# A change to a kernel

A Trainium2 kernel in raw Bass. Each change is traced through the code before it is run; then its result is given, and at the end why.

## The inputs

From the reference program:

~~~python
D_MODEL = 1024
BATCH = 1
SEQ = 512
DEPTH = 1
CHUNK = 64
Q_BLOCK = 128
N_MEM = 256
HEAD_DIM = 64
A_HEADS = 4
A_QK_DIM = HEAD_DIM
A_V_DIM = 2 * HEAD_DIM
B_HEADS = 8
B_DIM = HEAD_DIM
B_LEFT_CHUNKS = 8
B_BAND = B_LEFT_CHUNKS + 1
REL_CLIP = 128
C_HEADS = 4
C_DIM = 128
D_FF = 2816
ROPE_THETA = 10000.0
EPS = 1e-6
NEG = -1e30
N_BRANCH = 3
A_Q = A_HEADS * 2 * A_QK_DIM
A_V = A_HEADS * A_V_DIM
B_W = B_HEADS * B_DIM
C_W = C_HEADS * C_DIM
BRANCH_W = 512
IN_COLS = 2 * A_Q + A_V + 3 * B_W + C_W
_first_inputs = first_inputs
_narrow_inputs = first_inputs
MEM_LEN = 256
NSA_HEADS = 16
NSA_KV_GROUPS = 4
NSA_HPG = NSA_HEADS // NSA_KV_GROUPS
CMP_LEN = 32
CMP_STRIDE = 16
CMP_HIDDEN = 256
SEL_BLOCK = 64
SEL_TOPK = 8
WINDOW = 512
ROPE_THETA_2 = 500000.0
ROPE_DIM = HEAD_DIM // 4
RNN_WIDTH = D_MODEL
RNN_BLOCKS = 16
RNN_BLOCK_DIM = RNN_WIDTH // RNN_BLOCKS
CONV_WIDTH = 4
RGLRU_C = 8.0
XATTN_HEADS = 4
XATTN_WIDTH = XATTN_HEADS * HEAD_DIM
D_FF_2 = 4 * D_MODEL
def setup_inputs(seed=0):
    out = dict(first_inputs(seed))
    for name, value in second_inputs(seed + 1).items():
        if name != "x":
            out[name + "_2"] = value
    return out
def setup_inputs(seed=0):
    import zlib
    import numpy as np
    out = dict(_drawn_inputs(seed))
    spreads = {}
    factors = {'mem_2': 8.0,
     'g_mix_2': 8.0,
     'w_in_2': 8.0,
     'cmp_pos_k_2': 8.0,
     'cmp_pos_v_2': 64.0,
     'w_cmp_k1_2': 8.0,
     'w_cmp_k2_2': 8.0,
     'w_cmp_v1_2': 8.0,
     'w_cmp_v2_2': 8.0,
     'conv_w_2': 64.0,
     'conv_b_2': 64.0,
     'w_rg_a_2': 64.0,
     'b_rg_a_2': 64.0,
     'w_rg_i_2': 64.0,
     'b_rg_i_2': 64.0,
     'rg_lambda_2': 64.0,
     'g_mem_2': 8.0,
     'w_mem_kv_2': 8.0,
     'w_xo_2': 8.0,
     'w_o_2': 8.0,
     'g_mlp_2': 64.0,
     'g_final_2': 8.062,
     'w_up_2': 6.456,
     'w_down_2': 5.896}
    for name, (base, spread) in spreads.items():
        noise = np.random.default_rng([zlib.crc32(name.encode()), seed]).standard_normal(out[name].shape)
        drawn = base * np.exp(spread * noise) if base else spread * noise
        out[name] = __import__('jax').numpy.asarray(drawn.astype(out[name].dtype))
    for name, factor in factors.items():
        out[name] = (out[name] * factor).astype(out[name].dtype)
    return out
~~~

## The kernel

This version passes the check below. Parts that the changes do not touch are left out, as marked.

~~~python
import math
from contextlib import ExitStack
import numpy as np
import concourse.bass as bass
from concourse import mybir
F32 = mybir.dt.float32
F32R = mybir.dt.float32r
ACT = mybir.ActivationFunctionType
ALU = mybir.AluOpType
AX = mybir.AxisListType
P = 128
T = 512
TT = T // P
D = 1024
DC = D // P
MEM = 256
# ... lines 17 to 52 left out
        at, n = CST_COLS[name]
# ... lines 54 to 81 left out
def build(nc, a, out):
    ctx = ExitStack()
    with ctx:
        sem = lambda name: ctx.enter_context(nc.semaphore(name))
# ... lines 86 to 104 left out
        hH = place("hH", [P, DC, T], F32R)
        hL = place("hL", [P, DC, T], F32R)
        wraw = [place(f"wraw{s}", [P, 2048]) for s in range(2)]
        whi = [place(f"whi{s}", [P, 2048], F32R) for s in range(2)]
        wlo = [place(f"wlo{s}", [P, 2048], F32R) for s in range(2)]
        mk_at = top[0]
        mkT = place("mkT", [P, 4, MEM])
# ... lines 112 to 128 left out
        oas = place("oas", [P, 3, 4, TT])
# ... lines 130 to 138 left out
        oa_junk = place("oa_junk", [P, T], at=S_at + 10240)
        def C(name):
# ... lines 141 to 145 left out
        ident = C("ident")
        rb_at = CST_COLS["cosA"][0]
        Rb = cst[:, rb_at:rb_at + T]
# ... lines 149 to 162 left out
        oT = place("oT", [P, 12, T])
# ... lines 164 to 171 left out
        QT = place("QT", [P, 4, T])
        KT = place("KT", [P, 4, T])
# ... lines 174 to 186 left out
        kcv = place("kcv", [P, 4, T])
# ... lines 188 to 212 left out
        kT2 = place("kT2", [P, 4, T])
# ... lines 214 to 217 left out
        ngT = place("ngT", [48, T], at=S_at)
        qx = place("qx", [P, 2, T])
# ... lines 220 to 229 left out
        ps = [ctx.enter_context(nc.psum_tensor(f"ps{b}", [P, T], F32)) for b in range(8)]
# ... lines 231 to 234 left out
        w_lo = [sem(f"w_lo{s}") for s in range(2)]
        slot0_used = sem("slot0_used")
        mm_full = [sem(f"mm_full{b}") for b in range(8)]
        mm_free = [sem(f"mm_free{b}") for b in range(8)]
# ... lines 239 to 245 left out
        turn_full, turn_free = sem("turn_full"), sem("turn_free")
        def rows(w):
            return w.rearrange("(c p) n -> p c n", p=P)
        def cols_of(w, base, step, n=256):
            return lambda i: rows(w)[:, :, bass.ds(i * step + base, n)]
        stages = {}
        count = {"k": 0, "b": [0] * 8, "s0": 0}
        def stage(name, its, src, shp, banks, rel):
            stages[name] = dict(its=its, src=src, shp=shp, k0=count["k"], m0=list(count["b"]), rel=rel,
                                s0=count["s0"], name=name)
            count["k"] += its
            for b in banks:
                count["b"][b] += its
            if rel[0] is None:
                count["s0"] += its
# ... lines 261 to 273 left out
        W2 = a["w_in_2"][0]
# ... lines 275 to 280 left out
        for n in range(3):
            wb = a["w_branch"][0, n]
            stage(f"gate{n}", 4, [cols_of(a["w_gate"][0], 1024 * n, 256), cols_of(wb, 0, 256)],
# ... lines 284 to 286 left out
        quad_stage("kc", 1, W2, 1024)
        quad_stage("gr", 2, W2, 3632)
        quad_stage("xr", 2, W2, 2608)
        quad_stage("m1", 2, W2, 4912 + 1024)
# ... lines 291 to 297 stand in the diff
        quad_stage("wo2", 2, a["w_o_2"][0], 0)
        for half in range(2):
            quad_stage(f"mu{half}", 4, a["w_up_2"][0], 2048 * half)
# ... lines 301 to 318 left out
        G0, at = {}, 0
# ... lines 320 to 322 left out
        PREP, ta, ca = {}, 0, 0
# ... lines 324 to 328 left out
        red0, at = {}, 0
# ... lines 330 to 343 left out
        lam_sum, lam_exp, y_done, y1_done, y2_done, merged = (sem(x) for x in ("lam_sum", "lam_exp", "y_done", "y1_done", "y2_done", "merged"))
# ... lines 345 to 348 left out
        attn_at = {}
# ... lines 350 to 355 left out
        s_full, s_taken, s_masked, s_exp, s_norm = (sem(x) for x in ("s_full", "s_taken", "s_masked", "s_exp", "s_norm"))
        t_full, t_free, pv_done, o_free = (sem(x) for x in ("t_full", "t_free", "pv_done", "o_free"))
        bias_ready, pair_ready = sem("bias_ready"), sem("pair_ready")
        oa_sq, oa_sd, oa_ready = (sem(x) for x in ("oa_sq", "oa_sd", "oa_ready"))
        S_RING, T_RING, PV_RING, O_RING = 4, 2, 3, 2
# ... lines 361 to 366 left out
        def _(sp):
# ... lines 368 to 375 left out
            for S in stages.values():
                def body(i, S=S):
                    for s in range(2):
                        if S["k0"]:
                            sp.wait_ge(w_lo[s], i + S["k0"])
# ... lines 381 to 396 left out
        def _(pool):
# ... lines 398 to 404 left out
            for h in range(8 + 2):
                if h >= 2:
                    b = bias4[(h - 2) % 4]
                    if h < 6:
                        pool.wait_ge(o_free, O_RING + attn_at["B"]["O0"])
                    else:
                        pool.wait_ge(s_masked, attn_at["B"]["S0"] + 8 * ((h - 4) // 2))
                    pool.wait_ge(bias_in[h % 2], 16 * (h // 2))
                    pool.tensor_tensor(b[:, :], bias_raw[:, h % 2, :], C("mask_chunk"), ALU.add).then_inc(bias_ready, 1)
# ... lines 414 to 446 left out
            pool.wait_ge(y1_done, DC)
# ... lines 448 to 451 left out
            pool.wait_ge(pv_done, PV_RING + attn_at["X"]["M0"])
# ... lines 453 to 456 left out
        class Order:
            def __init__(self, eng, sem_):
                self.eng, self.sem, self.n, self.i, self.per = eng, sem_, 0, None, 0
# ... lines 460 to 476 left out
        def full(S, b, i):
            return i + (S["m0"][b] + 1)
        def free_before(S, b, i):
            return i + (S["m0"][b] + 1)
        def free_after(S, b, i):
            return i + (S["m0"][b] + 2)
        def act_split(act, S, s, i):
            if S["name"] == LAST and isinstance(i, int) and i == S["its"] - 1:
                return
            act.wait_ge(w_raw[s], i * 16 + 16 * (S["k0"] + 2))
            if S["rel"][s] is None:
                act.wait_ge(slot0_used, i + (S["s0"] + 1))
            else:
                act.wait_ge(mm_full[S["rel"][s]], full(S, S["rel"][s], i))
            act.activation(whi[s][:, :], wraw[s][:, :], ACT.Copy).then_inc(w_hi[s], 1)
        def dve_split(dve, S, s, i):
            if S["name"] == LAST and isinstance(i, int) and i == S["its"] - 1:
                return
            dve.wait_ge(w_hi[s], i + (S["k0"] + 2))
            dve.tensor_tensor(wlo[s][:, :], wraw[s][:, :], f32(whi[s][:, :]), ALU.subtract).then_inc(w_lo[s], 1)
# ... lines 497 to 507 left out
        def lag_of(kind):
            return 4 if kind in "ANX" else 3
        def width(kind, m, qt):
            if m == "c":
                return 4 * NC32
            return MEM if kind in ("C", "X") else P * (qt + 1)
        def turned(kind, t):
            return kind != "A" or t % 2 == 1
        def turn_no(kind, t):
            return t // 2 if kind == "A" else t
        def last_of_map(kind, t):
            if kind == "A":
                return t // 8 if t % 8 == 7 else None
            if kind == "C":
                return t // 4 if t % 4 == 3 else None
            if kind == "N":
                return t // 4 * 2 + t % 2 if t % 4 >= 2 else None
            return t // 2 if t % 2 == 1 else None
        class Step:
            def __init__(self, name, i, t, k):
                A = attn_at[name]
                self.name, self.kind, self.i, self.k = name, name[0], i, k
                kind = self.kind
                self.h, self.m, self.qt = step_of(kind, t)
                self.first = t == 0
                self.s = i * A["n"] + A["S0"] + t
                self.bank, self.c = ps[4 + self.s % 4], self.s % 4
                ring = Sm[0:4] + Sm[5:6] if kind == "B" else Sm[0:lag_of(kind) + 2]
                self.Sm = ring[k % len(ring)]
                self.n = width(kind, self.m, self.qt)
                self.turned = turned(kind, t)
                self.u = i * A["turns"] + A["T0"] + turn_no(kind, t)
                self.tbank = ps[self.u % 2]
                apart = 2 if kind == "N" else 1
                ends = [x for x in range(t, A["n"], apart) if last_of_map(kind, x) is not None]
                self.map = last_of_map(kind, ends[0])
                self.ends_map = ends[0] == t
                self.M = i * A["maps"] + A["M0"] + self.map
                group = self.map if kind in ("A", "C") else self.map % 2 if kind == "N" else 0
                self.g = group
                self.G = i * A["groups"] + A["O0"] + group
                self.obank = ps[2 + self.G % 2]
                place_ = self.map // 2 if kind == "N" else 0 if kind in ("A", "C") else self.map
                self.starts_group = place_ == 0
                self.ends_group = place_ == {"N": 8, "B": 3, "X": 3}.get(kind, 0)
            def pt(self):
                if not paired(self.kind):
                    return PT[self.M % 2]
                if self.m == "c":
                    return PTc[2 * self.g:2 * self.g + 2]
                ring = PTr if self.kind == "B" else PTr2
                return [ring[:, self.M % 4, h, :] for h in range(2)]
            def pt_free(self):
                return self.M + PV_RING - (3 if paired(self.kind) else 1)
# ... lines 562 to 571 stand in the diff
                    for q in range(TT):
                        mm = pe.matmul(e.bank[:, q * NC32:(q + 1) * NC32], q_of(e, q), k_of(e, NC32), start=True, stop=True)
# ... lines 574 to 580 stand in the diff
                    for q in range(TT):
                        mm = pe.transpose(e.tbank[0:NC32, q * P:(q + 1) * P], e.Sm[:, q * NC32:(q + 1) * NC32], ident)
                else:
                    for kc in range(e.n // P):
                        mm = pe.transpose(e.tbank[:, kc * P:(kc + 1) * P], e.Sm[:, kc * P:(kc + 1) * P], ident)
                mm.then_inc(t_full, 1)
            def values(e):
                pe.wait_ge(t_free, e.u + T_RING + 1)
                if e.starts_group:
                    pe.wait_ge(o_free, e.G + 1)
                v_of(e, e.pt(), e.obank).then_inc(pv_done, 1)
            for slot in range(0, len(seq) + lag, 2):
                for s in (slot, slot + 1):
                    if s <= last:
# ... lines 595 to 601 stand in the diff
        def act_attention(act, names, o_to):
            seq, lag = steps(names)
            last = len(seq) - 1
            for slot in range(len(seq) + lag - 1):
                if slot <= last:
                    e = seq[slot]
# ... lines 608 to 610 left out
                    else:
# ... lines 612 to 614 left out
                        act.activation(e.Sm[:, 0:e.n], e.Sm[:, 0:e.n], ACT.Exp, bias=st[:, 8 + e.c:9 + e.c],
                                       scale=-1.0, accum_out=st[:, 12 + e.c:13 + e.c]).then_inc(s_exp, 1)
# ... lines 617 to 629 left out
                        dst = dst[:, 0:nk, e.qt * P:(e.qt + 1) * P]
                    act.activation(dst, src, ACT.Copy).then_inc(t_free, 1)
                for te in ((t - 4, t - 3, t - 2, t - 1, t) if t == last else (t - 4,)):
                    if te < 0 or not (seq[te].ends_map and seq[te].ends_group):
# ... lines 634 to 647 stand in the diff
            last = len(seq) - 1
            for slot in range(len(seq) + 1):
                if slot <= last:
                    e = seq[slot]
                    s_, n = e.Sm, e.n
                    dve.wait_ge(s_full, e.s + 1)
                    if e.m == "c":
                        order(dve.tensor_tensor(s_[:, 0:n], e.bank[:, 0:n], C("mask_cmp"), ALU.add))
                        v = s_[:, 0:n].rearrange("p (q k) -> p q k", q=TT)
                        order(dve.tensor_reduce(st[:, 32:36], v, AX.X, ALU.max))
# ... lines 658 to 696 left out
        def attention_over(eng, name):
            A = attn_at[name]
            eng.wait_ge(t_free, T_RING + A["T0"] + A["its"] * A["turns"])
            eng.wait_ge(o_free, O_RING + A["O0"] + A["its"] * A["groups"])
        def mm3(pe, o, lh, ll, rh, rl, start, stop):
            pe.matmul(o, lh, rh, start=start, stop=False)
            pe.matmul(o, lh, rl, start=False, stop=False)
            return pe.matmul(o, ll, rh, start=False, stop=stop)
        def pe_cols(pe, S, banks, rh, rl, ready, n=T, fresh=False, between={}):
            def body(i, chunks_outside=False):
                for s in range(2):
                    nk, nc_ = S["shp"][s]
                    pe.wait_ge(w_lo[s], i + (S["k0"] + 1))
# ... lines 710 to 713 left out
                    if chunks_outside and s == 0:
                        for b in banks[s]:
                            pe.wait_ge(mm_free[b], free_before(S, b, i))
                        for kc in range(nk):
                            ready(pe, s, kc)
                            for g, b in enumerate(banks[s]):
                                mm = product(g, b, kc)
                                if kc == nk - 1:
                                    mm.then_inc(mm_full[b], 1)
# ... lines 723 to 725 left out
                    for g, b in enumerate(banks[s]):
                        pe.wait_ge(mm_free[b], free_before(S, b, i))
# ... lines 728 to 731 left out
                        mm.then_inc(mm_full[b], 1)
# ... lines 733 to 744 left out
        def pe_toks(pe, S, i, lh, ll, ready, tiles=TT, fresh=False, between={}):
            for s in range(2):
                pe.wait_ge(w_lo[s], i + (S["k0"] + 1))
                outside = fresh and s == 0
                for n in range(4 * tiles):
                    k, t = (n // tiles, n % tiles) if outside else (n % 4, n // 4)
                    if s == 0 and k == 0:
                        pe.wait_ge(mm_free[t], free_before(S, t, i))
# ... lines 753 to 758 left out
                    if kc == 7:
                        mm.then_inc(mm_full[t], 1)
# ... lines 761 to 775 left out
        def pe_spread(pe, n, bank):
            pe.wait_ge(diag_ready, n)
            pe.matmul(ps[bank][:, :], ones[:, :], diag[:, :, :].rearrange("p a b -> p (a b)"), start=True, stop=True).then_inc(rr_full, 1)
# ... lines 779 to 786 left out
        def pe_turn(pe, name, cols, nchunks, tiles=TT, src=None):
            t0, c0 = PREP[name]
            if name == "m2":
                pe.wait_ge(mm_free[1], free_after(stages["m2"], 1, 0))
# ... lines 791 to 794 left out
            for c in range(nchunks):
                if c0 + c >= 4:
                    pe.wait_ge(turn_free, c0 + c - 3)
# ... lines 798 to 805 stand in the diff
                if s == 0 or kc >= 4:
                    pe.wait_ge(h_lo, 8 * j + kc + 1)
            return ready
# ... lines 809 to 828 left out
        def pv_a(e, src, ob):
# ... lines 830 to 841 left out
        def pv_b(e, src, ob):
            return pv_pair(ob, e.map, e.map + 1, lambda h, kc: Vt[:, kc, e.i * P + HD * h:e.i * P + HD * h + HD], src)
        def pv_c(e, src, ob):
# ... lines 845 to 848 left out
        def pv_nx(e, src, ob):
# ... lines 850 to 859 left out
        def rows_of(n):
            return slice(HD * n, HD * n + HD)
        def toks(q):
            return slice(q * P, (q + 1) * P)
# ... lines 864 to 893 left out
        def _(pe):
# ... lines 895 to 923 left out
            pe.wait_ge(turn_free, 6)
            pe_norm(pe, "ffn1")
            pe_ffn(pe, 1, "ffn1")
            pe_toks(pe, stages["aq"], 0, hH, hL, hset_ready("mix"), fresh=True,
                    between={("chunk", 2): lambda: pe_sums(pe, "mix")})
            pe_spread(pe, NORM["mix"] + 1, 5)
            pe_toks(pe, stages["ak"], 0, hH, hL, no_wait)
# ... lines 931 to 939 stand in the diff
            pe_toks(pe, stages["bk"], 0, hH, hL, no_wait)
# ... lines 941 to 953 stand in the diff
                    if s == 1:
                        pe_.wait_ge(o_lo, 4 * n + kc + 1)
                pe_cols(pe, stages[f"gate{n}"], QUAD,
                        lambda i, s, kc, n=n: hH[:, kc, :] if s == 0 else oH[n % 2][:, kc, :],
                        lambda i, s, kc, n=n: hL[:, kc, :] if s == 0 else oL[n % 2][:, kc, :], ready)
# ... lines 959 to 970 left out
            pe_cols(pe, stages["m1"], QUAD, hh, hl, no_wait)
            for n in range(2):
                pe_toks(pe, stages["q"], n, hH, hL, no_wait)
                if n:
                    pe_turn(pe, "q0", k2_cols, 4)
            pe_toks(pe, stages["ksv"], 0, hH, hL, no_wait)
            pe_turn(pe, "q1", k2_cols, 4)
# ... lines 978 to 1002 stand in the diff
                return q2[rows_of(e.h // 2), 4 * int(e.name[1]) + 2 * e.i + e.h % 2, toks(q)]
            def k_of(e, n):
                if e.kind == "X":
# ... lines 1006 to 1012 stand in the diff
            for s in range(2):
                pe.wait_ge(w_lo[s], S["k0"] + 1)
                for g in range(4):
                    b = 4 * s + g
                    pe.wait_ge(mm_free[b], free_before(S, b, 0))
                    for kc in range(2):
                        pe.wait_ge(ox_lo, kc + 1)
                        at = kc * 512 + g * P
                        mm = mm3(pe, ps[b][:, :], whi[s][:, at:at + P], wlo[s][:, at:at + P], oxH[:, kc, :], oxL[:, kc, :], kc == 0, kc == 1)
                    mm.then_inc(mm_full[b], 1)
# ... lines 1023 to 1042 left out
        def act_hset(act, name, src_ready, src):
            j = HSET[name]
            for c in range(DC):
                src_ready(c)
                act.activation(hH[:, c, :], src(c), ACT.Copy).then_inc(h_hi, 1)
# ... lines 1048 to 1055 left out
        def act_hi(act, name, c):
            act.activation(hH[:, c, :], xT[:, c, :], ACT.Copy, scale=gain_of(name, c)).then_inc(h_hi, 1)
        def act_sq(act, j, c, i=0):
            act.wait_ge(sq_used, i * 2 + (8 * j + c + 1))
            act.activation(sqb[c % 2][:, :], xT[:, i * 2 + c, :], ACT.Square).then_inc(sq_ready, 1)
        def act_ffn_up(act, n, half):
            S = stages[f"up{n}{half}"]
            g0 = G0[f"{n}{half}"]
            def body(i):
                for g in range(2):
                    if n == 2:
                        act.wait_ge(mm_free[g], free_after(S, g, i))
                        act.activation(act_t[g][:, :], act_t[g][:, :], ACT.Silu).then_inc(silu_done, 1)
                    else:
                        act.wait_ge(mm_full[g], full(S, g, i))
                        act.wait_ge(mm_free[2 + g], free_before(S, 2 + g, i))
                        act.activation(act_t[g][:, :], ps[g][:, :], ACT.Silu).then_inc(mm_free[g], 1)
                act_split(act, S, 0, i)
                for g in range(2):
                    act.wait_ge(mm_free[2 + g], free_after(S, 2 + g, i))
# ... lines 1076 to 1078 left out
        def act_down(act, key, j=None, nxt=None):
            pair = j == NORM["final"]
            S = stages[key]
            def body(i):
                for s in range(2):
                    act_split(act, S, s, i)
                    if j is not None:
                        act.wait_ge(mm_free[2 * s], free_after(S, 2 * s, i))
                        if pair:
                            for m in range(2):
                                act.wait_ge(sq_used, i * 4 + (8 * j + 2 * s + m + 1))
                                gain = {"scale": vec[:, bass.ds(i * 2 + (VEC_COLS["final_norm"][0] + s), 1)]} if m else {}
                                act.activation(sqb[m][:, :], xT[:, i * 2 + s, :], ACT.Square, **gain).then_inc(sq_ready, 1)
# ... lines 1092 to 1100 left out
        def act_quad(act, name, evac, after=None):
            S = stages[name]
            def body(i):
                for b in range(4):
                    act.wait_ge(mm_full[b], full(S, b, i))
                    evac(i, b)
                    if b % 2 == 1:
                        act_split(act, S, b // 2, i)
                if after:
                    after(i)
            loop(act, S["its"], body)
        def act_tok_norm(act, name, tiles, heads, tkb):
# ... lines 1113 to 1118 left out
            for t in range(tiles):
                r = {} if name == "mk" else {"scale": st[:, 4 + t:5 + t]}
                act.wait_ge(mm_full[t], full(S, t, 0))
                if r0 + t >= 2:
                    act.wait_ge(tok_red, r0 + t - 1)
                act.activation(sqb[t % 2][:, :], ps[t][:, :], ACT.Square, **r).then_inc(tok_sq, 1)
# ... lines 1125 to 1133 left out
        def act_turned(act, name, n, dst, scale=1.0, w=T):
            _, c0 = PREP[name]
            for c in range(n):
                act.wait_ge(turn_full, c0 + c + 1)
                act.activation(dst(c), ps[4 + (c0 + c) % 4][:, 0:w], ACT.Copy, scale=scale).then_inc(turn_free, 1)
        def act_plain_toks(act, name, i, dst, tiles=TT, src=lambda t: ps[t][:, :], r_at=None):
            S = stages[name]
            for t in range(tiles):
                r = {} if r_at is None else {"scale": st[:, r_at + t:r_at + t + 1]}
                act.wait_ge(mm_full[t], full(S, t, i))
# ... lines 1144 to 1146 left out
        def _(act):
# ... lines 1148 to 1158 left out
            for s in range(2):
                act.wait_ge(w_raw[s], 16)
                act.activation(whi[s][:, :], wraw[s][:, :], ACT.Copy).then_inc(w_hi[s], 1)
# ... lines 1162 to 1174 left out
            for t in range(MT):
                act.wait_ge(mm_full[t], full(S, t, 0))
# ... lines 1177 to 1187 left out
            for n, name in enumerate(("aq", "ak")):
                act_split(act, stages[name], 0, 0)
                if n:
                    act_turned(act, "aq", 4, lambda c: QT[:, c, :])
                act_tok_norm(act, name, TT, 8, tk)
            act_split(act, stages["av"], 0, 0)
# ... lines 1194 to 1199 stand in the diff
                act_split(act, stages[name], 0, 0)
                if n:
                    act_turned(act, "bq", 4, lambda c: QT[:, c, :], gs[:, 1:2])
                act_tok_norm(act, name, TT, 8, tk)
                if n == 0:
                    act_turned(act, "oa", 4, lambda c: oT[:, c, :], gs[:, 0:1])
            act_split(act, stages["bv"], 0, 0)
            act_plain_toks(act, "bv", 0, lambda t: Vt[:, t, :], r_at=4)
            act_turned(act, "bk", 4, lambda c: KT[:, c, :], V("b_k"))
            act_attention(act, ["B"], lambda e: oT[:, e.i + 4, :])
# ... lines 1210 to 1213 left out
            def split_o(n):
                if n == 2:
                    act.wait_ge(mm_full[3], full(stages["gate0"], 3, 3))
                for c in range(4):
                    act.activation(oH[n % 2][:, c, :], oT[:, 4 * n + c, :], ACT.Copy).then_inc(o_hi, 1)
            act.wait_ge(o_free, O_RING + attn_at["C"]["O0"] + 4)
            act.wait_ge(turn_free, PREP["cq"][1] + 4)
            split_o(0)
            split_o(1)
            for n in range(3):
                S = stages[f"gate{n}"]
                def body(i, S=S, n=n):
                    for g in range(2):
                        act.wait_ge(mm_free[g], free_after(S, g, i))
# ... lines 1228 to 1238 left out
            def resid_evac(name, j, nxt):
                S = stages[name]
                def evac(i, b):
                    act.wait_ge(mm_free[b], free_after(S, b, i))
                    act.wait_ge(sq_used, 8 * j + 4 * i + b + 1)
                    act.activation(sqb[b % 2][:, :], xT[:, 4 * i + b, :], ACT.Square).then_inc(sq_ready, 1)
# ... lines 1245 to 1255 left out
            def g_evac(i, b):
                act.wait_ge(mm_free[b], free_after(stages["gr"], b, i))
# ... lines 1258 to 1284 left out
                act.activation(rg[:, c, :], rg[:, c, :], ACT.Tanh, scale=sp8[:, 7, c:c + 1]).then_inc(rg_t, 1)
            def gate_evac(name):
                def evac(i, b):
                    n = 4 * i + b
# ... lines 1289 to 1301 stand in the diff
                               src=lambda t: ps[t][:, :].rearrange("p (g j d) -> p g j d", g=2, j=4), r_at=76)
            for n, name in enumerate(("ksv", "kwv")):
                S = stages[name]
                act_split(act, S, 0, 0)
                if n == 0:
                    act_turned(act, "q1", 4, lambda c: q2[:, 4 + c, :], 0.125)
                for t in range(TT):
                    act.wait_ge(mm_full[t], full(S, t, 0))
                    r = st[:, 76 + t:77 + t]
                    act.activation(tk2[:, t, 256 * n:256 * n + 256], ps[t][:, 0:256], ACT.Copy, scale=r)
                    act.activation(v2[:, t, 256 * n:256 * n + 256], ps[t][:, 256:512], ACT.Copy, scale=r).then_inc(mm_free[t], 1)
# ... lines 1313 to 1325 stand in the diff
            act_quad(act, "m0", gate_evac("m0"))
            S = stages["xo"]
            for s in range(2):
                for g in range(4):
                    b = 4 * s + g
                    act.wait_ge(mm_full[b], full(S, b, 0))
                    act.activation(yx[:, b, :], ps[b][:, :], ACT.Copy).then_inc(mm_free[b], 1)
                act_split(act, S, s, 0)
            last_gate = gate_evac("m2g")
# ... lines 1335 to 1347 left out
            for half in range(2):
                S = stages[f"mu{half}"]
                def body(i, S=S, half=half):
                    g0 = 16 * half
                    k0 = G0[f"m{half}"]
                    for b in range(4):
                        act.wait_ge(mm_free[b], free_after(S, b, i))
                        act.activation(gH[:, i * 4 + b, :], act_t[b % 2][:, :], ACT.Square).then_inc(g_hi, 1)
                        act.wait_ge(g_lo, i * 4 + (k0 + b - 1))
                        act.activation(prod[b % 2][:, :], act_t[b % 2][:, :], ACT.Square).then_inc(g_prod, 1)
# ... lines 1358 to 1384 left out
        def dve_lo(dve, j, c, src):
            dve.wait_ge(h_hi, 8 * j + c + 1)
            dve.tensor_tensor(hL[:, c, :], src, f32(hH[:, c, :]), ALU.subtract).then_inc(h_lo, 1)
# ... lines 1388 to 1400 left out
        def dve_ffn_up(dve, n, half):
            S = stages[f"up{n}{half}"]
            g0 = G0[f"{n}{half}"]
            def body(i):
                if n == 2:
                    for g in range(2):
                        dve.wait_ge(mm_full[g], full(S, g, i))
                        dve.wait_ge(mm_free[2 + g], free_before(S, 2 + g, i))
                        dve.tensor_tensor(act_t[g][:, :], ps[g][:, :], Rb, ALU.mult).then_inc(mm_free[g], 1)
                dve_split(dve, S, 0, i)
                for g in range(2):
                    dve.wait_ge(mm_full[2 + g], full(S, 2 + g, i))
                    if n == 2:
                        dve.wait_ge(silu_done, i * 2 + (g0 - G0["20"] + g + 1))
                    else:
                        dve.wait_ge(mm_free[g], free_after(S, g, i))
# ... lines 1417 to 1422 left out
        def dve_down(dve, order, key, scale, nxt=None, factor=False):
            S = stages[key]
            def body(i):
                for s in range(2):
                    dve.wait_ge(mm_full[2 * s], full(S, 2 * s, i))
# ... lines 1428 to 1498 left out
        def _(dve):
# ... lines 1500 to 1524 left out
            for s in range(2):
                dve.wait_ge(w_hi[s], 1)
                dve.tensor_tensor(wlo[s][:, :], wraw[s][:, :], f32(whi[s][:, :]), ALU.subtract).then_inc(w_lo[s], 1)
# ... lines 1528 to 1562 left out
            def after_turns(name, v=None):
                dve.wait_ge(turn_free, PREP[name][1] + 4)
                if v:
                    dve.wait_ge(mm_free[3], free_after(stages[v], 3, 0))
# ... lines 1567 to 1570 left out
            dve.wait_ge(o_free, O_RING + attn_at["B"]["O0"])
            for h in range(4):
                v = oT[:, h, :].rearrange("p (q d) -> p q d", q=TT)
                dve.tensor_tensor(v, v, oas[:, 2, h, :].unsqueeze(2).broadcast_to([P, TT, P]), ALU.mult).then_inc(oa_ready, 1)
# ... lines 1575 to 1585 left out
            def split_o(n):
                for c in range(4):
                    dve.wait_ge(o_hi, 4 * n + c + 1)
                    dve.tensor_tensor(oL[n % 2][:, c, :], oT[:, 4 * n + c, :], f32(oH[n % 2][:, c, :]), ALU.subtract).then_inc(o_lo, 1)
            split_o(0)
            split_o(1)
            for n in range(3):
                S = stages[f"gate{n}"]
                def body(i, S=S, n=n):
                    for g in range(2):
                        dve.wait_ge(mm_full[g], full(S, g, i))
                        dve.wait_ge(mm_free[2 + g], free_before(S, 2 + g, i))
                        dve.tensor_tensor(sg[g][:, :], ps[g][:, :], Rb, ALU.mult).then_inc(mm_free[g], 1)
                    dve_split(dve, S, 0, i)
                    for g in range(2):
                        dve.wait_ge(mm_full[2 + g], full(S, 2 + g, i))
# ... lines 1602 to 1605 left out
                        if n:
                            dve.wait_ge(mm_free[2 + g], free_after(S, 2 + g, i))
# ... lines 1608 to 1619 left out
            def resid(name, nxt):
                S = stages[name]
                def work(i, b):
                    dve.wait_ge(mm_full[b], full(S, b, i))
# ... lines 1624 to 1644 left out
            for m, at in enumerate((76, 4)):
                if m:
                    dve.wait_ge(rr_full, j + 1)
                dve.tensor_tensor(diag[:, :, :], ident.unsqueeze(1).broadcast_to([P, TT, P]),
# ... lines 1649 to 1661 stand in the diff
                for k in range(16):
                    if m and not k:
                        dve.wait_ge(cmp_h, 2)
                    dve.tensor_scalar(RB[:, k, :, :], Z[m][:, :, 2 * k:2 * k + 16 * (NCMP - 1) + 1:16],
                                      V("pos_k" if m == 0 else "pos_v", k), None, ALU.add).then_inc(cmp_rb, 1)
            dve.wait_ge(spilled, 16)
            def g_scale(i, b):
                dve.wait_ge(mm_full[b], full(stages["gr"], b, i))
                dve.tensor_tensor(gg[:, 4 * i + b, :], ps[b][:, :], Rb, ALU.mult).then_inc(mm_free[b], 1)
# ... lines 1671 to 1691 left out
            def conv(i, b):
                c = 4 * i + b
                dve.wait_ge(mm_full[b], full(stages["xr"], b, i))
                dve.tensor_tensor(xp[c % 2][:, 3:T + 3], ps[b][:, :], Rb, ALU.mult).then_inc(mm_free[b], 1)
                dve.wait_ge(mm_free[b], free_after(stages["xr"], b, i))
# ... lines 1697 to 1726 left out
            def scaled_gate(name, used, merge):
                def work(i, b):
                    c = 4 * i + b
                    dve.wait_ge(mm_full[b], full(stages[name], b, i))
                    if c >= 2:
                        dve.wait_ge(merged, used + c - 1)
                    dve.tensor_tensor(sgm[c % 2][:, :], ps[b][:, :], Rb, ALU.mult).then_inc(mm_free[b], 1)
                    if c:
                        dve.wait_ge(merge_done, used + c)
                        merge(c - 1)
                dve_quad(dve, name, work)
                dve.wait_ge(merge_done, used + DC)
# ... lines 1739 to 1750 stand in the diff
            for s in range(2):
                dve_split(dve, stages["ksv"], s, 0)
# ... lines 1753 to 1773 stand in the diff
            def merge(used, src, last):
                def work(c):
                    dve.tensor_tensor(src[:, c, :], src[:, c, :], sgm[c % 2][:, :], ALU.mult).then_inc(merged, 1)
                    dve.wait_ge(merged, used + c + 1)
# ... lines 1778 to 1797 left out
            for half in range(2):
                S = stages[f"mu{half}"]
                def body(i, S=S, half=half):
                    g0 = 16 * half
                    k0 = G0[f"m{half}"]
# ... lines 1803 to 1805 left out
                    for b in range(4):
                        dve.wait_ge(mm_full[b], full(S, b, i))
                        dve.wait_ge(g_prod, i * 4 + (g0 + b + 1))
                        dve.scalar_tensor_tensor(act_t[b % 2][:, :], ps[b][:, :], 0.0, Rb, ALU.max, ALU.mult).then_inc(mm_free[b], 1)
# ... lines 1810 to 1829 left out
        at, n = VEC_COLS[name]
# ... lines 1831 to 1848 left out
    at = np.clip(np.arange(P)[:, None] + T - P - np.arange(T)[None, :], -P, P) + P
# ... lines 1850 to 1863 left out
~~~

## The check

Each version is built for the chip and then run in the instruction-level simulator with its race detector on. The run must end, and the outputs must be finite and agree with the reference within bounds. A version can fail by a data race, a semaphore race, a deadlock, NaN or inf, wrong values, a read of memory that it has not written, or a refusal by the build. The simulator fills memory that was never written with NaN and refuses most reads of bytes that still belong to an earlier tile.

## Change 1, to the kernel above

~~~diff
--- before.py
+++ after.py
@@ -291,7 +291,7 @@
         tok_stage("q", 2, W2, 0)
         tok_stage("ksv", 1, W2, 1536)
         tok_stage("kwv", 1, W2, 2048)
-        stage("qx", 1, [cols_of(W2, 4656, 0), cols_of(W2, 2560, 0, 48)], [(8, 256), (8, 48)], range(4), [1, 2])
+        stage("qx", 1, [cols_of(W2, 2560, 0, 48), cols_of(W2, 4656, 0)], [(8, 48), (8, 256)], range(4), [2, 1])
         quad_stage("m0", 2, W2, 4912)
         stage("xo", 1, [cols_of(a["w_xo_2"][0], 0, 0, 512), cols_of(a["w_xo_2"][0], 512, 0, 512)], [(2, 512)] * 2, range(8), [3, 7])
         quad_stage("m2g", 2, W2, 4912 + 2048)
@@ -562,10 +562,11 @@
         def steps(names):
             at = [(n, i, t) for n in names for i in range(attn_at[n]["its"]) for t in range(attn_at[n]["n"])]
             return [Step(n, i, t, k) for k, (n, i, t) in enumerate(at)], lag_of(names[0])
-        def pe_attention(pe, names, q_of, k_of, v_of):
+        def pe_attention(pe, names, q_of, k_of, v_of, turn, chunk_of):
             seq, lag = steps(names)
             last = len(seq) - 1
             def score(e):
+                pe.wait_ge(turn_free, PREP[turn][1] + chunk_of(e) + 1)
                 if e.s >= S_RING:
                     pe.wait_ge(s_masked, e.s + 1 - S_RING)
                 if e.m == "c":
@@ -574,7 +575,7 @@
                 else:
                     mm = pe.matmul(e.bank[:, 0:e.n], q_of(e, e.qt), k_of(e, e.n), start=True, stop=True)
                 mm.then_inc(s_full, 1)
-            def turn(e):
+            def turned_over(e):
                 pe.wait_ge(s_norm, e.s + 1)
                 pe.wait_ge(t_free, e.u + 1)
                 if e.m == "c":
@@ -595,7 +596,7 @@
                         score(seq[s])
                 for t in (slot - lag, slot + 1 - lag):
                     if 0 <= t <= last and seq[t].turned:
-                        turn(seq[t])
+                        turned_over(seq[t])
                     for te in ((t - 2, t - 1, t) if t == last else (t - 2,) if t < last else ()):
                         if te >= 0 and seq[te].ends_map:
                             values(seq[te])
@@ -634,14 +635,6 @@
                         continue
                     e = seq[te]
                     act.wait_ge(pv_done, e.M + PV_RING + 1)
-                    if e.kind == "A":
-                        head = 2 * e.i + e.g
-                        if head:
-                            act.wait_ge(oa_sq, head)
-                        for q in range(TT):
-                            sq = act.activation(oa_junk[:, q * P:(q + 1) * P], e.obank[:, q * P:(q + 1) * P], ACT.Square,
-                                                accum_out=oas[:, 0, head, q:q + 1])
-                        sq.then_inc(oa_sq, 1)
                     act.activation(o_to(e), e.obank[:, :], ACT.Copy).then_inc(o_free, 1)
         def dve_attention(dve, order, names, mask_of, gate_of=None):
             seq, lag = steps(names)
@@ -798,8 +791,6 @@
                 for t in range(tiles):
                     mm = pe.transpose(ps[4 + (c0 + c) % 4][:, t * P:(t + 1) * P], cols(t, c), ident)
                 mm.then_inc(turn_full, 1)
-        def turns_over(name):
-            nc.tensor.wait_ge(turn_free, PREP[name][1] + 4)
         def hset_ready(name):
             j = HSET[name]
             def ready(pe, s, kc):
@@ -931,9 +922,8 @@
             pe_turn(pe, "aq", tk_cols, 4)
             pe_toks(pe, stages["av"], 0, hH, hL, no_wait)
             pe_turn(pe, "ak", tk_cols, 4)
-            turns_over("ak")
             pe_attention(pe, ["A"], lambda e, q: QT[rows_of(e.m), e.i * 2 + e.h, toks(q)],
-                         lambda e, n: KT[rows_of(e.m), e.i * 2 + e.h, 0:n], pv_a)
+                         lambda e, n: KT[rows_of(e.m), e.i * 2 + e.h, 0:n], pv_a, "ak", lambda e: 2 * e.i + e.h)
             attention_over(pe, "A")
             pe_toks(pe, stages["bq"], 0, hH, hL, no_wait)
             pe_turn(pe, "oa", lambda t, c: oT[:, c, t * P:(t + 1) * P], 4)
@@ -941,13 +931,13 @@
             pe_turn(pe, "bq", tk_cols, 4)
             pe_toks(pe, stages["bv"], 0, hH, hL, no_wait)
             pe_turn(pe, "bk", tk_cols, 4)
-            turns_over("bk")
-            pe_attention(pe, ["B"], lambda e, q: QT[rows_of(e.h), e.i, toks(q)], lambda e, n: KT[rows_of(e.h), e.i, 0:n], pv_b)
+            pe_attention(pe, ["B"], lambda e, q: QT[rows_of(e.h), e.i, toks(q)], lambda e, n: KT[rows_of(e.h), e.i, 0:n], pv_b,
+                         "bk", lambda e: e.i)
             attention_over(pe, "B")
             pe_toks(pe, stages["cq"], 0, hH, hL, no_wait)
             pe_turn(pe, "cq", tk_cols, 4)
-            turns_over("cq")
-            pe_attention(pe, ["C"], lambda e, q: QT[:, e.i * 2 + e.h, toks(q)], lambda e, n: mkT[:, e.i * 2 + e.h, 0:n], pv_c)
+            pe_attention(pe, ["C"], lambda e, q: QT[:, e.i * 2 + e.h, toks(q)], lambda e, n: mkT[:, e.i * 2 + e.h, 0:n], pv_c,
+                         "cq", lambda e: 2 * e.i + e.h)
             attention_over(pe, "C")
             for n in range(3):
                 def ready(pe_, s, kc, n=n):
@@ -978,25 +968,25 @@
             pe_toks(pe, stages["kwv"], 0, hH, hL, no_wait)
             S = stages["qx"]
             pe.wait_ge(w_lo[0], S["k0"] + 1)
+            pe.wait_ge(mm_free[2], free_before(S, 2, 0))
+            for kc in range(DC):
+                mm = mm3(pe, ps[2][0:48, :], whi[0][:, kc * 48:(kc + 1) * 48], wlo[0][:, kc * 48:(kc + 1) * 48],
+                         hH[:, kc, :], hL[:, kc, :], kc == 0, kc == 7)
+            mm.then_inc(mm_full[2], 1)
+            pe.wait_ge(w_lo[1], S["k0"] + 1)
             for g in range(2):
                 pe.wait_ge(mm_free[g], free_before(S, g, 0))
                 for kc in range(DC):
                     at = kc * 256 + g * P
-                    mm = mm3(pe, ps[g][:, :], whi[0][:, at:at + P], wlo[0][:, at:at + P], hH[:, kc, :], hL[:, kc, :], kc == 0, kc == 7)
+                    mm = mm3(pe, ps[g][:, :], whi[1][:, at:at + P], wlo[1][:, at:at + P], hH[:, kc, :], hL[:, kc, :], kc == 0, kc == 7)
                 mm.then_inc(mm_full[g], 1)
-            pe.wait_ge(w_lo[1], S["k0"] + 1)
-            pe.wait_ge(mm_free[2], free_before(S, 2, 0))
-            for kc in range(DC):
-                mm = mm3(pe, ps[2][0:48, :], whi[1][:, kc * 48:(kc + 1) * 48], wlo[1][:, kc * 48:(kc + 1) * 48],
-                         hH[:, kc, :], hL[:, kc, :], kc == 0, kc == 7)
-            mm.then_inc(mm_full[2], 1)
+                if g == 0:
+                    pe.wait_ge(mm_free[2], free_after(S, 2, 0))
+                    pe.wait_ge(mm_free[3], free_before(S, 3, 0))
+                    for t in range(TT):
+                        mm = pe.transpose(ps[3][:, t * 48:(t + 1) * 48], ngT[:, t * P:(t + 1) * P], ident[0:48, 0:48])
+                    mm.then_inc(mm_full[3], 1)
             pe_turn(pe, "kk", k2_cols, 4)
-            pe.wait_ge(mm_free[2], free_after(S, 2, 0))
-            pe.wait_ge(mm_free[3], free_before(S, 3, 0))
-            for t in range(TT):
-                mm = pe.transpose(ps[3][:, t * 48:(t + 1) * 48], ngT[:, t * P:(t + 1) * P], ident[0:48, 0:48])
-            mm.then_inc(mm_full[3], 1)
-            turns_over("kk")
             def q_of(e, q):
                 if e.kind == "X":
                     return qx[rows_of(e.h), e.i, toks(q)]
@@ -1006,7 +996,8 @@
                     return m2kT[rows_of(e.h), e.i, 0:n]
                 aa = int(e.name[1])
                 return kcT[rows_of(e.h // 2), aa, :] if e.m == "c" else kT2[rows_of(e.h // 2), (2 if e.m == "w" else 0) + aa, 0:n]
-            pe_attention(pe, ["N0", "N1", "X"], q_of, k_of, pv_nx)
+            pe_attention(pe, ["N0", "N1", "X"], q_of, k_of, pv_nx, "kk",
+                         lambda e: 3 if e.kind == "X" else {"c": 0, "s": 0, "w": 2}[e.m] + int(e.name[1]))
             attention_over(pe, "X")
             pe_cols(pe, stages["m0"], QUAD, hh, hl, no_wait)
             S = stages["xo"]
@@ -1194,6 +1185,14 @@
             act_plain_toks(act, "av", 0, lambda t: Vt[:, t, :], r_at=4)
             act_turned(act, "ak", 4, lambda c: KT[:, c, :])
             act_attention(act, ["A"], lambda e: oT[:, 2 * e.i + e.g, :])
+            act.wait_ge(o_free, O_RING + attn_at["A"]["O0"] + 4)
+            for head in range(4):
+                if head:
+                    act.wait_ge(oa_sq, head)
+                for q in range(TT):
+                    sq = act.activation(oa_junk[:, q * P:(q + 1) * P], oT[:, head, q * P:(q + 1) * P], ACT.Square,
+                                        accum_out=oas[:, 0, head, q:q + 1])
+                sq.then_inc(oa_sq, 1)
             act.wait_ge(oa_sq, 4)
             act.activation(oas[:, 1, :, :], oas[:, 0, :, :], ACT.Sqrt, bias=eps[:, 0:1], scale=1.0 / P).then_inc(oa_sd, 1)
             for n, name in enumerate(("bq", "bk")):
@@ -1289,13 +1288,14 @@
                     act.wait_ge(mm_free[b], free_after(stages[name], b, i))
                     act.activation(sgm[n % 2][:, :], sgm[n % 2][:, :], ACT.Sigmoid).then_inc(merge_done, 1)
                 return evac
-            act_quad(act, "m1", gate_evac("m1"))
             for c in range(DC):
                 act.wait_ge(rg_m2, c + 1)
                 act.activation(rg[:, c, :], rg[:, c, :], ACT.Sqrt).then_inc(rg_mult, 1)
-            act.wait_ge(y1_done, DC)
+            act_quad(act, "m1", gate_evac("m1"))
             for n in range(2):
                 act_split(act, stages["q"], 0, n)
+                if n == 0:
+                    act.wait_ge(y1_done, DC)
                 if n:
                     act_turned(act, "q0", 4, lambda c: q2[:, c, :], 0.125)
                 act_plain_toks(act, "q", n, lambda t: tk2[:, t, :].rearrange("p (j g d) -> p g j d", g=2, j=4),
@@ -1313,13 +1313,13 @@
                 act_split(act, S, 1, 0)
             S = stages["qx"]
             act_split(act, S, 0, 0)
-            act_turned(act, "kk", 4, lambda c: kT2[:, c, :])
             act.wait_ge(mm_full[3], full(S, 3, 0))
             act.activation(ng[:, :, :], ps[3][:, 0:192].rearrange("p (q n) -> p q n", q=TT), ACT.Sigmoid).then_inc(mm_free[3], 1)
-            act_split(act, S, 1, 0)
+            act_turned(act, "kk", 4, lambda c: kT2[:, c, :])
             act.wait_ge(qz_zero, 4)
             act_attention(act, ["N0", "N1", "X"],
                           lambda e: ox[:, e.i, :] if e.kind == "X" else yn[:, 4 * int(e.name[1]) + 2 * e.g + e.i, :])
+            act_split(act, S, 1, 0)
             act.wait_ge(o_free, O_RING + attn_at["X"]["O0"] + 2)
             for c in range(2):
                 act.activation(oxH[:, c, :], ox[:, c, :], ACT.Copy).then_inc(ox_hi, 1)
@@ -1649,13 +1649,13 @@
                                   st[:, at:at + 4].unsqueeze(2).broadcast_to([P, TT, P]), ALU.mult).then_inc(diag_ready, 1)
             dve_spread(dve, order, j + 1)
             def k_evac(i, b):
-                dve.wait_ge(mm_full[b], full(stages["kc"], b, i))
-                dve.tensor_tensor(kcv[:, b, :], ps[b][:, :], Rb, ALU.mult).then_inc(mm_free[b], 1)
-                if b == 1:
+                if b == 2:
                     dve.wait_ge(rr_full, j + 2)
                     for c in range(DC):
                         dve.scalar_tensor_tensor(xT[:, c, :], xT[:, c, :], V("final_norm", c), ps[6][:, :],
                                                  ALU.mult, ALU.mult).then_inc(h_tmp, 1)
+                dve.wait_ge(mm_full[b], full(stages["kc"], b, i))
+                dve.tensor_tensor(kcv[:, b, :], ps[b][:, :], Rb, ALU.mult).then_inc(mm_free[b], 1)
             dve_quad(dve, "kc", k_evac)
             def blocks(m):
                 dve.wait_ge(z_in[m], 16 * 8)
@@ -1739,12 +1739,11 @@
                 merge(DC - 1)
             def merge1(c):
                 dve.tensor_tensor(gg[:, c, :], gg[:, c, :], sgm[c % 2][:, :], ALU.mult).then_inc(merged, 1)
-            scaled_gate("m1", 0, merge1)
-            for c in range(DC):
                 dve.wait_ge(rg_mult, c + 1)
                 order(dve.tensor_tensor(gi[:, c, :], gi[:, c, :], rg[:, c, :], ALU.mult))
                 order(dve.tensor_tensor_scan(rg[:, c, :], av[:, c, :], gi[:, c, :], 0.0, ALU.mult, ALU.add))
                 dve.tensor_tensor(yacc[:, c, :], gg[:, c, :], rg[:, c, :], ALU.mult).then_inc(y1_done, 1)
+            scaled_gate("m1", 0, merge1)
             for n in range(2):
                 dve_split(dve, stages["q"], 0, n)
                 dve_tok_rope(dve, order, f"q{n}", "q", n)
@@ -1753,21 +1752,21 @@
             dve_split(dve, stages["kwv"], 0, 0)
             dve_tok_rope(dve, order, "kk", "kwv", 0)
             S = stages["qx"]
+            dve.wait_ge(mm_full[2], full(S, 2, 0))
+            dve.tensor_tensor(ngT[:, :], ps[2][0:48, :], Rb[0:48, :], ALU.mult).then_inc(mm_free[2], 1)
+            dve_split(dve, S, 0, 0)
             for g in range(2):
                 dve.wait_ge(mm_full[g], full(S, g, 0))
                 dve.scalar_tensor_tensor(qx[:, g, :], ps[g][:, :], 0.125, Rb, ALU.mult, ALU.mult).then_inc(mm_free[g], 1)
-            dve_split(dve, S, 0, 0)
-            dve.wait_ge(mm_full[2], full(S, 2, 0))
-            dve.tensor_tensor(ngT[:, :], ps[2][0:48, :], Rb[0:48, :], ALU.mult).then_inc(mm_free[2], 1)
-            dve.wait_ge(mm_free[3], free_after(stages["qx"], 3, 0))
+            dve.wait_ge(mm_free[3], free_after(S, 3, 0))
             order(dve.tensor_tensor(ng[:, :, 0:48:3], ng[:, :, 0:48:3], C("valid").unsqueeze(2).broadcast_to([P, TT, 16]), ALU.mult))
-            dve_split(dve, stages["qx"], 1, 0)
             dve.wait_ge(turn_free, PREP["kk"][1] + 4)
             def gate_of(e):
                 col = 3 * ((2 * int(e.name[1]) + e.h // 2) * 4 + 2 * e.i + e.h % 2) + "csw".index(e.m)
                 return ng[:, :, col] if e.qt is None or e.m == "c" else ng[:, e.qt, col:col + 1]
             dve_attention(dve, order, ["N0", "N1", "X"],
                           lambda e, n: C("mask_chunk")[:, 0:n] if e.kind == "X" else C("mask_causal")[:, T - n:T], gate_of)
+            dve_split(dve, S, 1, 0)
             for c in range(2):
                 dve.wait_ge(ox_hi, c + 1)
                 dve.tensor_tensor(oxL[:, c, :], ox[:, c, :], f32(oxH[:, c, :]), ALU.subtract).then_inc(ox_lo, 1)
~~~

### Trace

1. The diff, hunk by hunk.
 - `stage("qx", ...)`: the slots swap. Slot 0 now holds the 48 gate columns and slot 1 the 256 query columns; `rel` becomes `[2, 1]`.
 - `pe_attention`: new arguments `turn, chunk_of`, a per-step wait on `turn_free` in `score`, and a rename to `turned_over`.
 - `act_attention`: the kind-A squares from `e.obank` go; `turns_over` is removed.
 - The A, B, C and N/X calls pass "ak", "bk", "cq", "kk" and chunk functions in place of `turns_over`.
 - PE qx block: `ps[2]` first from `whi[0]`, then `ps[0]`, the `ps[3]` transposes, `ps[1]`, then the kk turns.
 - ACT: squares now read `oT` after attention; the Sqrt loop moves ahead of m1; the `y1_done` wait moves; the qx slot-1 split moves after attention.
 - DVE: the xT rescale in `k_evac` moves to b == 2; the scan moves into `merge1`; qx is reordered.

2. Stage qx. PE waits `w_lo[0]` and reads `whi[0][:, kc * 48:...]`, width 8*48 = 384; then `w_lo[1]` and `whi[1]` at `kc * 256 + g * P`, whose last column is 7*256+128+127 = 2047. Both match the new shapes. `rel[0] = 2`: ACT splits the next slot 0 after `mm_full[2]`, PE's only read of slot 0. `rel[1] = 1`: after `mm_full[1]`, which PE's in-order matmuls reach after both g. The slot accounting closes.

3. Can the qx order hang? PE computes `ps[2]`; DVE evacuates it into `ngT` and increments `mm_free[2]`. PE computes `ps[0]`, waits `free_after(S, 2, 0)`, transposes into `ps[3]` and increments `mm_full[3]`. ACT's preceding work is `act_split(act, S, 0, 0)`, needing only `mm_full[2]` and weights. DVE's next `dve_split(dve, S, 0, 0)` needs that ACT split. Each producer precedes its consumer. The slot-1 splits wait `mm_full[1]`, made before attention, and xo's slot 1 is consumed only after attention. No cycle appears.

4. Squares. `act.wait_ge(o_free, O_RING + ... + 4)` covers the four heads' copies into `oT`, which are ACT's own. `oa_junk` keeps its `oa_sq` chain between heads, with value `head` for head 1 to 3. The new reads concern written data. Closed.

5. The Sqrt loop before m1, with the scan in `merge1`. ACT waits `rg_m2`; its producer is in left-out lines, so what supplies it cannot be checked. DVE waits `rg_mult` of c + 1 inside the m1 gate, and ACT issues all eight Sqrts ahead of `act_quad(act, "m1", ...)`, so ACT's gate work is not needed for them. The read of `gg` in the `yacc` product follows its `merged` write by two `order`-ed instructions on DVE, with no printed `merged` wait of c + 1 between. The Trainium skill's page on VectorE states that one intervening op removed the measured stale read; whether `order` supplies the formal edge is in left-out lines. It remains a minor doubt.

6. `k_evac`. The rescale at b == 2 waits `rr_full` of j + 2 and precedes the evacuation of bank 2. Banks 0 and 1 are already released. `rr_full` comes from the PE spread on bank 6; its place in PE's stream is not printed, so this step rests there.

7. The attention waits. Old code waited `turn_free >= PREP[name][1] + 4`, meaning all four turned chunks had been copied out of PSUM. New code waits `PREP[turn][1] + chunk_of(e) + 1`. Question for the SBUF operands: is K chunk c written? `act_turned` increments `turn_free` after copying `ps[4 + (c0 + c) % 4]` into `dst(c)`, so c0 + c + 1 certifies chunk c. For N, chunks 0/1 serve "c"/"s" and 2/3 "w"; `kT2[..., (2 if e.m == "w" else 0) + aa]` matches. The operands close.

8. The removed wait had a second duty: the PSUM banks. A turn writes `ps[4 + (c0 + c) % 4]`; a score writes `e.bank = ps[4 + self.s % 4]`. These are the same four banks, 4 to 7. Which line now keeps a score off a bank whose turned chunk ACT has not yet read?

9. By hand for A. `last_of_map` gives `t // 8` at t % 8 == 7, and `group = self.map`, so eight steps belong to one head; `turned` on odd t fits pairs of m. Thus steps t = 0 to 7 of i = 0 are one head, with chunk 0. Their wait is `turn_free >= c0 + 1`. A is the first attention run. If S0 = 0 there, s = 0, 1, 2, 3 use banks 4, 5, 6, 7, and `if e.s >= S_RING` adds no wait for s < 4. The four turned chunks also occupy all four banks, whatever c0 is. At `turn_free = c0 + 1` only bank `4 + c0 % 4` is known read; three others may still await ACT.

10. With numbers: `pe.wait_ge(turn_free, 6)` before ffn1 suggests six earlier turns, making aq's c0 = 6 and ak's c0 = 10. Chunks 0 to 3 then lie in banks 6, 7, 4, 5. When ACT finishes chunk 0, `turn_free` = 11 and PE may issue step 0 into bank 4, while chunk 2 there is read by ACT only after chunk 1. Step 1 writes bank 5 over chunk 3, and step 3 writes bank 7 over chunk 1. A different c0 rotates the pairs but cannot save three banks with one release.

11. Does another wait order them? The waits in `pe_turn` concern only earlier chunks: `c0 + c - 3` at c = 3 asks for 10, the previous turn's copies. `s_masked` is not consulted for these steps. ACT's queue is in order, but PE does not wait on its later copies. Nothing printed orders PE's score write after ACT's read of the same PSUM bytes. The Trainium skill on PSUM says a TensorE write and a ScalarE access of one bank and quadrant together raise an error and harm the reads.

12. B, C and N/X have the same sharing. In the first four steps of each run `s_masked` concerns scores of the attention before and does not cover newly turned chunks. In B, the chunk index is `e.i`, so several early steps again run on one release.

13. Weighing. The qx reorder and squares close; the `merge1` read is a lesser doubt. The first failure expected is in attention A: score matmuls into banks 4 to 7 unordered with ACT's copies of the later "ak" chunks. KT could also take wrong values, but the race detector should report the unordered access first. The forecast is a data race.

Verdict before the run: it fails with a data race (chance of passing: 4 in 100).

### Result

The version failed with a data race.

~~~text
PsumBankConflict: PSUM bank conflict (core 0): PE WRITE(ps4) and the earlier Activation READ(ps4) both use PSUM bank 4, partitions 0-31, and nothing orders them: the earlier instruction is Activation instruction #206 and engine PE is only synchronized with Activation instructions through #204.
Prior Instruction I-9304 : ACT Activation wait:S[turn_full]>=13 out=[dt.float32@KT_114_set+1024:[[2048, 128], [1, 512]]] in=[dt.float32@ps4_set:[[512, 128], [1, 512]], 0, 1, 0] func=ActivationFunctionType.Copy  update:S[turn_free]++1
Current Instruction I-2052 :  PE Matmult wait:S[turn_free]>=11 out=[dt.float32@ps4_set:[[512, 128], [1, 128]]] in=[dt.float32@KT_114_set:[[2048, 64], [1, 128]], dt.float32@QT_113_set:[[2048, 64], [1, 128]]] start_tensor_calc=True stop_tensor_calc=True tile_size=(64, 128) tile_position=(0, 0)  update:S[s_full]++1
~~~

## Trying a fix

Steps 8 to 10 found it: PE's score write on `ps4` waits `turn_free` 11, while Activation's `KT` copy from `ps4`, at `turn_full` 13, is chunk 2. Each score must also wait for the chunk in its own bank. Separately, the moved squares write `oa_junk` after the last `o_free`, on which Pool's `bias4` writes rely; an alias there is likely.

~~~diff
--- before.py
+++ after.py
@@ -408,4 +408,5 @@
                     if h < 6:
                         pool.wait_ge(o_free, O_RING + attn_at["B"]["O0"])
+                        pool.wait_ge(oa_sq, 4)
                     else:
                         pool.wait_ge(s_masked, attn_at["B"]["S0"] + 8 * ((h - 4) // 2))
@@ -567,5 +568,6 @@
             last = len(seq) - 1
             def score(e):
-                pe.wait_ge(turn_free, PREP[turn][1] + chunk_of(e) + 1)
+                c0 = PREP[turn][1]
+                pe.wait_ge(turn_free, c0 + max(chunk_of(e), (e.s - c0) % 4) + 1)
                 if e.s >= S_RING:
                     pe.wait_ge(s_masked, e.s + 1 - S_RING)
~~~

For bank `4 + e.s % 4` the last turned chunk is `(e.s - c0) % 4`, so the larger of it and the operand's chunk orders both the PSUM bytes and K, in A, B, C and N/X alike. No count exceeds `c0 + 4`, the old bound. Pool's wait needs only ACT's four squares, which need nothing of Pool, so no cycle arises. The remaining risk is a hidden alias or order among the left-out lines, in the squares, `merge1` or `k_evac`. A pass is more likely than not. Chance of passing: 77 in 100.

The patched version passed the check.

The run confirms that the added waits suffice for the checker; the patched version was not run on a chip. The `max` cures the fault, but with c0 = 10 and, likely, `e.s` = 0, A's step 0 waits for chunk 2 and step 1 for all four, so from step 1 on A waits for as much as `turns_over` asked. The try's "and K, in A, B, C and N/X alike" is too wide: K is `mkT` in C, `m2kT` in X and `kcT` in the "c" steps of N, so there the wait does not serve to order K. The PSUM bytes are ordered in all of them. Pool's `oa_sq` wait guesses at left-out placements, those of `bias4` and of the `S_at` that `oa_junk` is placed from, so its need is unproven.

## Why change 1 failed

PE's write to a PSUM bank must be ordered after the last earlier read of that bank in the same quadrant, by this wait or by another, whatever the matmul's operands need. Here no other wait did it. Before the change `turns_over` gave both, since ACT had then copied out all four turned chunks. The fault is real on a chip too: the Trainium skill's PSUM page says a TensorE write and a ScalarE read together on one bank and quadrant raise `PSUM_COLLISION` and mostly give the reader wrong data.

The trace in hindsight. The forecast was right. Steps 8 to 11 decided it; step 10's guess that "ak" starts at 10 fits the waits 11 and 13.

Step 3 is false at "xo's slot 1": the stage after qx is m0, so qx's last split prepares m0's slot 1, which PE still reads only after attention. Step 7 is false at "chunks 0/1 serve "c"/"s"": `k_of` gives "c" `kcT`, and of these two only "s" reads those `kT2` chunks.

Steps 5, 6 and 9 rest partly on left-out lines (`rg_m2`, `rr_full`, `step_of`). The `merge1` doubt of step 5 stands unchanged in the patched version, so the checker does not object to it. Step 4 closed the squares without asking what the last `o_free` had covered besides `oT`: the `oa_junk` writes now come after it, and whether any other engine relied on that order rests on left-out placements.

To carry over. When a wait for all copies out of PSUM is narrowed to the one chunk an instruction reads, check separately that this wait or another still orders the instruction after the last read of the bank it writes, by computing both bank indices.
